# A change to a kernel

A Trainium2 kernel in raw Bass. Each change is traced through the code before it is run; then its result is given, and at the end why.

## The inputs

From the reference program:

~~~python
D_MODEL = 1024
BATCH = 1
SEQ = 2048
DEPTH = 1
DEC_BATCH = 1
DEC_SEQ = 64
PAST_LEN = 128
CHUNK = 64
MIX_WIDTH = D_MODEL
ATTN_WIDTH = MIX_WIDTH // 2
POOL_WIDTH = MIX_WIDTH - ATTN_WIDTH
HEAD_DIM = 64
N_HEADS = ATTN_WIDTH // HEAD_DIM
POOL_WINDOWS = (2, 4, 8, 16)
N_POOL_GROUPS = len(POOL_WINDOWS)
POOL_GROUP = POOL_WIDTH // N_POOL_GROUPS
POOL_HIST = max(POOL_WINDOWS) - 1
Q_BLOCK = 128
EPS = 1e-6
IN_COLS = 4 * ATTN_WIDTH + N_HEADS + 2 * POOL_WIDTH
kernel_name = "fox_pool_hybrid_stream_step"
_drawn_inputs = setup_inputs
def setup_inputs(seed: int = 0) -> dict:
    key = jax.random.key(seed)
    ks = jax.random.split(key, 20)
    f32 = jnp.float32
    D = D_MODEL
    nrm = lambda k, s: jax.random.normal(k, s, f32)
    return {
        "x_prompt": nrm(ks[0], (BATCH, SEQ, D)),
        "x_sample": nrm(ks[1], (DEC_BATCH, DEC_SEQ, D)),
        "c_prompt": nrm(ks[2], (BATCH, D)),
        "c_sample": nrm(ks[3], (DEC_BATCH, D)),
        "cache_k": nrm(ks[4], (DEPTH, DEC_BATCH, PAST_LEN, N_HEADS, HEAD_DIM)),
        "cache_v": nrm(ks[5], (DEPTH, DEC_BATCH, PAST_LEN, N_HEADS, HEAD_DIM)),
        "cache_logf": jax.nn.log_sigmoid(nrm(ks[6], (DEPTH, DEC_BATCH, PAST_LEN, N_HEADS)) + 2.0),
        "state_pool": nrm(ks[7], (DEPTH, DEC_BATCH, POOL_HIST, POOL_WIDTH)),
        "norm_g": 1.0 + 0.05 * nrm(ks[8], (DEPTH, D)),
        "w_ada": 0.3 * D ** -0.5 * nrm(ks[9], (DEPTH, D, 3 * D)),
        "b_ada": 0.02 * nrm(ks[10], (DEPTH, 3 * D)),
        "w_in": D ** -0.5 * nrm(ks[11], (DEPTH, D, IN_COLS)),
        "b_f": 0.1 * nrm(ks[12], (DEPTH, N_HEADS)),
        "w_pool": POOL_GROUP ** -0.5 * nrm(ks[13], (DEPTH, N_POOL_GROUPS, POOL_GROUP, POOL_GROUP)),
        "pool_scale": 1.0 + 0.1 * nrm(ks[14], (DEPTH, POOL_WIDTH)),
        "w_out": MIX_WIDTH ** -0.5 * nrm(ks[15], (DEPTH, MIX_WIDTH, D)),
        "final_g": 1.0 + 0.05 * nrm(ks[16], (D,)),
    }
def setup_inputs(seed=0):
    import zlib
    import numpy as np
    out = dict(_drawn_inputs(seed))
    spreads = {}
    factors = {'cache_k': 8.0, 'cache_v': 8.0, 'cache_logf': 8.0, 'state_pool': 8.0, 'pool_scale': 7.873}
    for name, (base, spread) in spreads.items():
        noise = np.random.default_rng([zlib.crc32(name.encode()), seed]).standard_normal(out[name].shape)
        drawn = base * np.exp(spread * noise) if base else spread * noise
        out[name] = __import__('jax').numpy.asarray(drawn.astype(out[name].dtype))
    for name, factor in factors.items():
        out[name] = (out[name] * factor).astype(out[name].dtype)
    return out
~~~

## The kernel

This version passes the check below. Parts that the changes do not touch are left out, as marked.

~~~python
from contextlib import ExitStack
import concourse.bass as bass
from concourse import mybir
F32 = mybir.dt.float32
F32R = mybir.dt.float32r
BF16 = mybir.dt.bfloat16
ALU = mybir.AluOpType
ACT = mybir.ActivationFunctionType
AX = mybir.AxisListType.X
P = 128
D = 1024
KT = D // P
SEQ = 2048
DEC = 64
# ... lines 15 to 20 left out
HIST = 15
A = 512
T = SEQ + DEC
TC = T + PAST
NQ = SEQ // P
# ... lines 26 to 33 left out
ROW_CP, ROW_CS, ROW_G, ROW_B, ROW_PS, NROWS = 0, 8, 16, 24, 48, 52
class Scope(ExitStack):
    def __init__(self, nc, tag):
        super().__init__()
        self.nc, self.tag = nc, tag
    def sb(self, name, shape, dt=F32):
        return self.enter_context(self.nc.sbuf_tensor(f"{self.tag}_{name}", shape, dt))
    def ps(self, name, shape, dt=F32):
        return self.enter_context(self.nc.psum_tensor(f"{self.tag}_{name}", shape, dt))
    def sem(self, name):
        return self.enter_context(self.nc.semaphore(f"{self.tag}_{name}"))
def raw(x):
    return x.bitcast(F32)
# ... lines 47 to 58 left out
        self.j, self.slot, self.turn = j, j % slots, j // slots
# ... lines 60 to 68 left out
ACC_RING, M_RING, F_RING, ROW_RING, HL_RING, D_RING = 5, 3, 2, 2, 2, 2
# ... lines 70 to 127 left out
K_CHUNKS = [ch.i for ch in TILE_CHUNKS if ch.tile.kind == "K"]
def stage_project(nc, io, keep, dram):
    ODD = [1.0 / n for n in (15, 13, 11, 9, 7, 5, 3)]
    NM = NT * HEADS
# ... lines 132 to 138 stand in the diff
            al = a.sb("al", [P, KT, T])
        hhi = s.sb("hhi", [P, KT, T], F32R)
        hlo = s.sb("hlo", [P, KT, T], F32R)
        st = s.sb("st", [P, 6, NT])
        sc = s.sb("silu", [P, 2 * KT])
        one_b = s.sb("one_b", [P, KT])
        fx = s.sb("fx", [P, HEADS, NT])
        lf = s.sb("lf", [P, NT + 1, HEADS])
        bfb = s.sb("bfb", [P, HEADS])
        pastf = s.sb("pastf", [P, HEADS])
        spt = s.sb("spt", [P, GROUPS, HIST])
        utail = s.sb("utail", [P, 2, GROUPS, HIST])
# ... lines 151 to 163 stand in the diff
            wraw = b.sb("wraw", [P, KT, P])
            whi, wlo = [None] * 2, [None] * 2
            for n in range(2):
                whi[n] = b.sb(f"whi{n}", [P, KT, P], F32R)
# ... lines 168 to 175 left out
            with Scope(nc, "fgt") as f:
# ... lines 177 to 181 left out
            gsc = b.sb("gsc", [P, T])
            sa = b.sb("sa", [P, HIST + 512])
            sb_ = b.sb("sb", [P, HIST + 512])
            dhi = [b.sb(f"dhi{n}", [P, 512], F32R) for n in range(D_RING)]
            dlo = [b.sb(f"dlo{n}", [P, 512], F32R) for n in range(D_RING)]
        with Scope(nc, "vps") as a:
            xps = [a.ps(f"xps{n}", [P, D]) for n in range(2)]
            with Scope(nc, "ada") as b:
                ada = [b.ps(f"acc{n}", [P, 512]) for n in range(4)]
            vps = [a.ps(f"vps{n}", [P, 2, 512]) for n in range(2)]
        acc = [s.ps(f"acc{n}", [P, 512]) for n in range(ACC_RING)]
# ... lines 193 to 202 stand in the diff
        v_out = [s.sem(f"v_out{n}") for n in range(2)]
        vs_out = [s.sem(f"vs_out{n}") for n in range(2)]
        names = ("wt_in", "wt_hi", "wt_lo", "full", "free_a", "free_d", "split_hi", "kf_ok", "m_done", "m_free", "wp_in", "wp_ok",
                 "early_ok", "ck_in", "sp_in", "f_step", "f_exp", "f_ok", "f_hi", "f_part", "f_out",
                 "d_step", "d_ok", "z_hi", "z_lo", "fill")
        (wt_in, wt_hi, wt_lo, full, free_a, free_d, split_hi, kf_ok, m_done, m_free, wp_in, wp_ok,
         early_ok, ck_in, sp_in, f_step, f_exp, f_ok, f_hi, f_part, f_out,
         d_step, d_ok, z_hi, z_lo, fill) = (s.sem(f"t_{n}") for n in names)
        of_out = [s.sem(f"of_out{n}") for n in range(F_RING)]
        row_out = [s.sem(f"row_out{n}") for n in range(ROW_RING)]
        hl_out = [s.sem(f"hl_out{n}") for n in range(HL_RING)]
        cols, ident = keep["cols"], keep["ident"]
        rows = ah[0:NROWS, KT - 1, 528:528 + P]
# ... lines 216 to 224 stand in the diff
        GATE_SLOT = (GATE_AT + 2) % 2
        ITEMS = NT + 1
        block = s.enter_context(nc.Block())
        def rows_of(t):
            return DEC if t == NQ else P
        def token_rows(name, t):
            return io[f"{name}_prompt"][0, 0, t * P:(t + 1) * P] if t < NQ else io[f"{name}_sample"][0, 0]
        def turn_slot(t):
            return t % 2 if t < GATE_AT + 2 else (t + 1) % 2
        def v_slot(t):
            return (t + 1) % 2
        def v_uses(t):
            return (t + 1) // 2
        def split_slots(t, even):
            v = vs[:, v_slot(t), :, :].rearrange("p (a g e) c -> p a g e c", a=2, e=2)
# ... lines 240 to 243 left out
        def v_full_of(t):
            return vf[:, v_slot(t), :].rearrange("p (a c) -> p a c", a=2)
        def u_pieces(c0, n):
            prompt = min(n, max(0, SEQ - c0))
            pieces = [(HIST + c0, 0, prompt)] if prompt else []
            return pieces + ([(U_DEC + HIST + c0 + prompt - SEQ, prompt, n - prompt)] if prompt < n else [])
        def k_blocks(ch):
            end = min(ch.n, SEQ - ch.c0)
# ... lines 252 to 277 left out
        def m_wait(eng, sem, key, ahead):
            eng.wait_ge(sem, M_USES[key].j + ahead)
        def store_v(sp, t):
            n, b = rows_of(t), v_slot(t)
            sp.wait_ge(vf_ok, t + 1)
            sp.dma_start(token_rows("v", t).rearrange("s h d -> s (h d)"), vf[0:n, b, :]).then_inc(v_out[b], 16)
            sp.wait_ge(vlo_ok, t + 2)
            sp.dma_start(dram["v"][t, 0:n, :], raw(vs[0:n, b, :, :]).rearrange("p h c -> p (h c)")).then_inc(vs_out[b], 16)
# ... lines 286 to 291 left out
        def store_chunk(sp, ch):
            t, cs = ch.tile, slice(ch.c0, ch.c0 + ch.n)
            if t.split:
                use = HL_USES[ch.i]
                name = "k" if t.kind == "K" else "q"
                sp.wait_ge(free_d, SPLIT_CHUNKS.index(ch.i) + 1)
                sp.dma_start(dram[name][t.g, 0, :, cs], raw(ohi[use.slot][:, 0:ch.n])).then_inc(hl_out[use.slot], 16)
                sp.dma_start(dram[name][t.g, 1, :, cs], raw(olo[use.slot][:, 0:ch.n])).then_inc(hl_out[use.slot], 16)
            elif t.kind == "AG":
                use = F_USES[ch.i]
                sp.wait_ge(free_a, PLAIN_CHUNKS.index(ch.i) + 1)
                sp.dma_start(dram["ag"][t.g, :, cs], of[use.slot][:, 0:ch.n]).then_inc(of_out[use.slot], 16)
        @block.sync
        def _(sp):
            small = [("c_prompt", ROW_CP, KT), ("c_sample", ROW_CS, KT), ("norm_g", ROW_G, KT),
                     ("b_ada", ROW_B, 24), ("pool_scale", ROW_PS, GROUPS)]
            for name, r, n in small:
                sp.dma_start(rows[r:r + n, :], io[name].rearrange("a (k p) -> (a k) p", p=P)).then_inc(rows_in, 16)
            for k in range(KT):
                sp.dma_start(slab[:, k, :], wada[:, k, 0:2 * D]).then_inc(ada_in[k], 16)
            for n, k in enumerate((slice(0, 4), slice(4, 8))):
# ... lines 313 to 325 stand in the diff
            for t in range(NT):
                if t == GATE_AT:
                    sp.wait_ge(g_ok, 2)
                    sp.dma_start(dram["gate"][:, :], grow).then_inc(g_out, 16)
# ... lines 330 to 332 left out
            sp.wait_ge(v_full, NT)
            sp.dma_start(of[F_USES["cache"].slot][:, :], io["cache_k"][0, 0].rearrange("s h d -> s (h d)")).then_inc(ck_in, 16)
            sp.dma_start(of[F_USES["state"].slot][0:HIST, :], io["state_pool"][0, 0]).then_inc(sp_in, 16)
            for kind, x in PROJECT_EVENTS:
# ... lines 337 to 341 left out
                elif kind == "state":
                    use = HL_USES["cache"]
                    m_wait(sp, m_free, ("cache", 0), 1)
                    for part, src in enumerate((ohi, olo)):
                        sp.dma_start(dram["k"][:, part, :, T:TC].rearrange("g p c -> p g c"),
                                     raw(src[use.slot][:, :]).rearrange("p (g c) -> p g c", g=PAIRS)).then_inc(hl_out[use.slot], 16)
# ... lines 348 to 350 left out
                    sp.dma_start(sa[:, 0:GROUPS * P].rearrange("p (g c) -> p g c", g=GROUPS),
                                 io["w_pool"][0].rearrange("g c d -> c g d")).then_inc(wp_in, 16)
                elif kind == "f_turn":
                    sp.wait_ge(f_ok, 1)
                    sp.dma_start(io["logf_prompt"][0, 0].rearrange("(t p) h -> p t h", p=P), lf[:, 0:NQ, :]).then_inc(f_out, 16)
                    sp.dma_start(io["logf_sample"][0, 0], lf[0:DEC, NQ, :]).then_inc(f_out, 16)
# ... lines 357 to 373 left out
                elif kind == "z":
# ... lines 375 to 377 left out
                    for part, src in enumerate((ohi, olo)):
                        sp.dma_start(dram["z"][part, PAIRS + g, :, p0:p0 + w], raw(src[use.slot][:, 0:w])).then_inc(hl_out[use.slot], 16)
                elif kind == "tails":
                    use = ROW_USES["tails", x]
                    m_wait(sp, m_free, ("tails", x), 1)
                    dst = io["pool_prompt"][0, 0] if x == 0 else io["pool_sample"][0, 0]
                    sp.dma_start(dst, row[use.slot][0:HIST, :]).then_inc(row_out[use.slot], 16)
# ... lines 385 to 387 left out
            for n in range(2):
                sp.wait_ge(hl_out[n], 32 * sum(1 for v in HL_USES.values() if v.slot == n))
                sp.wait_ge(of_out[n], 16 * sum(1 for k, v in F_USES.items() if v.slot == n and k not in ("cache", "state")
                                               and TILE_CHUNKS[k].tile.kind == "AG"))
                sp.wait_ge(row_out[n], 16 * sum(row_dmas(k) for k, v in ROW_USES.items() if v.slot == n))
        @block.gpsimd
        def _(pool):
            pool.memset(ident[:, :], 0.0).then_inc(const, 1)
            pool.memset(keep["mask"][:, :], 0.0).then_inc(const, 1)
            pool.memset(one[:, :], 1.0).then_inc(const, 1)
            pool.wait_ge(const, 3)
            pool.affine_select(out=ident[:, :], in_=ident[:, :], compare_op=ALU.not_equal, fill=1.0, base=0,
                               pattern=[[-1, P]], channel_multiplier=1).then_inc(const, 1)
            pool.affine_select(out=keep["mask"][:, :], in_=keep["mask"][:, :], compare_op=ALU.is_ge, fill=MASKED,
                               base=0, pattern=[[-1, P]], channel_multiplier=1).then_inc(const, 1)
            pool.affine_select(out=tri[:, :], in_=one[:, :], compare_op=ALU.is_ge, fill=0.0,
# ... lines 404 to 410 stand in the diff
            for t in range(NT):
                n = rows_of(t)
                pool.wait_ge(hi_ok, t + 1)
                pool.tensor_tensor(hlo[:, :, t * P:t * P + n], hf[:, t % 2, :].rearrange("p (k c) -> p k c", k=KT)[:, :, 0:n],
                                   raw(hhi[:, :, t * P:t * P + n]), ALU.subtract).then_inc(lo_ok, 1)
            for t in TILES:
                pool.wait_ge(wt_hi, t.n + 1)
                pool.tensor_tensor(wlo[t.n % 2][:, :, :], wraw[:, :, :], raw(whi[t.n % 2][:, :, :]),
                                   ALU.subtract).then_inc(wt_lo, 1)
        @block.tensor
        def _(pe):
            def turn(t):
                n, b = rows_of(t), turn_slot(t)
                pe.wait_ge(xn_ok, t + 1)
                if t == GATE_AT + 2:
                    pe.wait_ge(hf_ok, KT * t)
                elif t == GATE_AT + 3:
                    pe.wait_ge(g_ok, 2)
                elif t >= 2:
                    pe.wait_ge(hf_ok, KT * (t - 1))
                for k in range(KT):
# ... lines 432 to 443 stand in the diff
                pe.wait_ge(lo_ok, t + 1)
                if t >= 2:
                    pe.wait_ge(vlo_ok, t)
                ts = slice(t * P, t * P + n)
                for k in range(KT):
                    if t == 0:
                        pe.wait_ge(w_lo, k + 1)
                    for h, w in ((hhi, vhi_w), (hhi, vlo_w), (hlo, vhi_w)):
                        for half, (a0, a1) in enumerate(V_HALF):
                            mm = pe.matmul(vps[t % 2][0:n, half, 0:a1 - a0], h[:, k, ts], w[:, k, a0:a1],
                                           start=(k == 0 and h is hhi and w is vhi_w), stop=(k == KT - 1 and h is hlo))
                mm.then_inc(v_full, 1)
# ... lines 456 to 474 stand in the diff
                if t + 2 < NT:
                    turn(t + 2)
                value(t)
            for kind, x in PROJECT_EVENTS:
# ... lines 479 to 482 left out
                if kind == "chunk":
# ... lines 484 to 487 left out
                    if before in SPLIT_CHUNKS:
                        pe.wait_ge(free_d, SPLIT_CHUNKS.index(before) + 1)
                    elif before >= 0:
                        pe.wait_ge(free_a, PLAIN_CHUNKS.index(before) + 1)
                    out, cs = acc[x.i % ACC_RING][:, 0:x.n], slice(x.c0, x.c0 + x.n)
                    if x.i == ACC_RING - 1:
                        pe.wait_ge(vlo_ok, ITEMS)
                    for k in range(KT):
                        pe.matmul(out, w[0][:, k, :], hhi[:, k, cs], start=(k == 0), stop=False)
                        pe.matmul(out, w[1][:, k, :], hhi[:, k, cs], start=False, stop=False)
                        mm = pe.matmul(out, w[0][:, k, :], hlo[:, k, cs], start=False, stop=(k == KT - 1))
                    mm.then_inc(full, 1)
                elif kind == "cache":
                    pe.wait_ge(ck_in, 16)
                    pe.wait_ge(vlo_ok, ITEMS)
                    src = of[F_USES["cache"].slot]
                    for g in range(PAIRS):
                        mm = pe.transpose(bank[:, g * P:(g + 1) * P], src[:, g * P:(g + 1) * P], ident[:, :])
                    mm.then_inc(m_done, 1)
                elif kind == "state":
                    pe.wait_ge(sp_in, 16)
                    src = of[F_USES["state"].slot]
                    for g in range(GROUPS):
                        mm = pe.transpose(bank[:, 16 * g:16 * g + HIST], src[0:HIST, g * P:(g + 1) * P], ident[0:HIST, 0:HIST])
                    mm.then_inc(m_done, 1)
                elif kind == "f_sum":
                    pe.wait_ge(f_ok, 2)
                    NF = NQ * HEADS
                    for out, l, c in ((bank[:, 0:NF], lf[:, 0:NQ, :].rearrange("p t h -> p h t"), cum[:, 0:NQ, :].rearrange("p t h -> p h t")),
                                      (bank[:, NF:NF + 2 * HEADS], lf[:, NQ:NQ + 2, :], cum[:, NQ:NQ + 2, :])):
                        pe.matmul(out, tri[:, :], l, start=True, stop=False)
                        mm = pe.matmul(out, one[:, :], c, start=False, stop=True)
# ... lines 520 to 524 left out
                elif kind == "k_rows":
                    pe.wait_ge(kf_ok, K_CHUNKS.index(x.i) + 1)
                    src = of[F_USES[x.i].slot]
                    for b, (o, n) in enumerate(k_blocks(x)):
                        mm = pe.transpose(bank[0:n, b * P:(b + 1) * P], src[:, o:o + n], ident[:, :])
# ... lines 530 to 538 left out
                elif kind == "tails":
                    pe.wait_ge(d_ok, NP * GROUPS)
                    for g in range(GROUPS):
                        mm = pe.transpose(bank[0:HIST, g * P:(g + 1) * P], utail[:, x, g, :], ident[:, :])
                    mm.then_inc(m_done, 1)
        @block.scalar
        def _(act):
# ... lines 546 to 553 left out
            def square(t):
                n = rows_of(t)
                act.wait_ge(x_in[t % 2], 16 * (t // 2 + 1))
                if t >= 1:
                    act.wait_ge(sq, t)
                act.activation(junk[0:n, :], xt[0:n, t % 2, :], ACT.Square, accum_out=st[0:n, 0, t:t + 1]).then_inc(sq, 1)
            def root(t):
                n = rows_of(t)
                act.wait_ge(var, 2 * t + 2)
                act.activation(st[0:n, 3, t:t + 1], st[0:n, 2, t:t + 1], ACT.Sqrt).then_inc(rs, 1)
            def norm(t):
                n = rows_of(t)
                if t >= 2:
                    act.wait_ge(xturn, t - 1)
                act.wait_ge(nr, 3 * t + 3)
                act.activation(xn[0:n, t % 2, :], xt[0:n, t % 2, :], ACT.Copy, scale=st[0:n, 5, t:t + 1]).then_inc(xn_ok, 1)
                load_x(t + 2)
            def high(t):
# ... lines 572 to 575 left out
                act.activation(hhi[:, :, t * P:t * P + n], hf[:, t % 2, :].rearrange("p (k c) -> p k c", k=KT)[:, :, 0:n],
                               ACT.Copy).then_inc(hi_ok, 1)
            def values(t):
                n, b = rows_of(t), v_slot(t)
                if t >= 0:
                    src = vps[t % 2][0:n, :, 0:HALF]
                    act.wait_ge(v_full, t + 1)
                    if t >= 1:
                        act.wait_ge(v_out[b], 16 * (v_uses(t) - (b == 0)))
                    act.activation(v_full_of(t)[0:n], src, ACT.Copy).then_inc(vf_ok, 1)
                else:
                    act.wait_ge(cv_in, 16)
                    src = v_full_of(t)
                if t >= 1:
                    act.wait_ge(vs_out[b], 16 * v_uses(t))
# ... lines 591 to 596 stand in the diff
                    act.wait_ge(full, NCH * (n - 1))
                act.activation(whi[n % 2][:, :, :], wraw[:, :, :], ACT.Copy).then_inc(wt_hi, 1)
            load_x(0)
# ... lines 600 to 618 stand in the diff
            high(0)
            values(-1)
            for t in range(NT):
                if t + 3 < NT:
                    norm(t + 3)
                if t + 1 < NT:
                    high(t + 1)
                if t + 4 < NT:
                    square(t + 4)
# ... lines 628 to 634 stand in the diff
            for kind, x in PROJECT_EVENTS:
                if kind == "weights":
                    weights(x)
                elif kind == "chunk":
                    t, src = x.tile, acc[x.i % ACC_RING][:, 0:x.n]
                    act.wait_ge(full, x.i + 1)
                    if t.kind in ("K", "AG"):
# ... lines 642 to 645 left out
                        elif before is not None and TILE_CHUNKS[before].tile.kind == "K":
                            m_wait(act, m_done, ("k_rows", before), 1)
                        elif before is not None:
                            act.wait_ge(of_out[use.slot], of_ags(use))
                    if t.kind == "K":
                        act.activation(of[use.slot][:, 0:x.n], src, ACT.Copy).then_inc(kf_ok, 1)
# ... lines 652 to 659 left out
                    elif t.kind == "U":
                        if x.c == 0 and t.g >= 1:
                            act.wait_ge(d_ok, NP * t.g)
                        for to, a0, n in u_pieces(x.c0, x.n):
                            last = act.activation(u[:, to:to + n], src[:, a0:a0 + n], ACT.Copy)
                        last.then_inc(free_a, 1)
                    if t.split:
                        use = HL_USES[x.i]
                        if use.turn:
                            act.wait_ge(hl_out[use.slot], 32 * use.turn)
                        act.activation(ohi[use.slot][:, 0:x.n], src, ACT.Copy, scale=SCALE if t.kind == "Q" else 1.0).then_inc(split_hi, 1)
# ... lines 671 to 688 left out
        def _(dve):
            def stats(t):
                n = rows_of(t)
                r = [st[0:n, i, t:t + 1] for i in range(6)]
                dve.wait_ge(sq, t + 1)
                dve.tensor_scalar(r[1], r[0], 1.0 / D, EPS, ALU.mult, ALU.add).then_inc(var, 1)
                dve.wait_ge(var, 2 * t + 1)
                dve.reciprocal(r[2], r[1]).then_inc(var, 1)
                dve.wait_ge(rs, t + 1)
                dve.tensor_scalar(r[4], r[3], r[3], r[1], ALU.mult, ALU.mult).then_inc(nr, 1)
                dve.wait_ge(nr, 3 * t + 1)
                dve.tensor_scalar(r[5], r[4], -0.5, 1.5, ALU.mult, ALU.add).then_inc(nr, 1)
                dve.wait_ge(nr, 3 * t + 2)
                dve.tensor_scalar(r[5], r[5], r[3], None, ALU.mult).then_inc(nr, 1)
# ... lines 703 to 713 left out
            def lows(t):
# ... lines 715 to 717 left out
                if t >= 0:
                    last = dve.tensor_tensor(fx[0:n, :, t], vps[t % 2][0:n, 0, HALF:HALF + HEADS], bfb[0:n, :], ALU.add)
                if t == NT - 1:
                    last.then_inc(f_step, 1)
                for d, x, hi in zip(split_slots(t, False), heads(src), split_slots(t, True)):
                    last = dve.tensor_tensor(d[0:n], x, raw(hi[0:n]), ALU.subtract)
                last.then_inc(vlo_ok, 1)
            def pool_part(g, p):
# ... lines 726 to 732 left out
                dve.wait_ge(free_a, PLAIN_CHUNKS.index(NCH * tile_of["U", g] + chunk) + 1)
# ... lines 734 to 741 left out
                while n < win_n:
                    dst = bufs[0]
                    step(dve.tensor_tensor(dst[:, 2 * n - 1:end], src[:, 2 * n - 1:end], src[:, n - 1:end - n], ALU.add))
                    src, n, bufs = dst, 2 * n, bufs[::-1]
# ... lines 746 to 749 left out
                step(dve.scalar_tensor_tensor(out=d, in0=src[:, HIST:end], scalar=1.0 / win_n, in1=here[:, HIST:end],
                                              op0=ALU.mult, op1=ALU.subtract))
                if p == NP - 1:
                    dve.tensor_copy(utail[:, 0, g, :], u[:, SEQ:SEQ + HIST])
# ... lines 754 to 757 left out
                dve.tensor_tensor(dlo[i % D_RING][:, 0:w], d, raw(dhi[i % D_RING][:, 0:w]), ALU.subtract).then_inc(d_ok, 1)
                dve.wait_ge(d_ok, i + 1)
            d_count = [0]
            tile_of = {(t.kind, t.g): t.n for t in TILES}
            dve.wait_ge(turned, 1)
# ... lines 763 to 784 stand in the diff
            dve.wait_ge(ab, 4)
            modulate(0)
            stats(3)
            modulate(1)
            lows(-1)
            dve.wait_ge(small_in, 32)
            dve.tensor_copy(lf[:, NT, :], pastf[:, :]).then_inc(f_ok, 1)
# ... lines 792 to 806 stand in the diff
            def step(ins):
                nonlocal count
                count += 1
                ins.then_inc(f_step, 1)
# ... lines 811 to 818 left out
            step(dve.tensor_scalar(q, e, 2.0, None, ALU.add))
# ... lines 820 to 823 left out
            for c in ODD:
                step(dve.scalar_tensor_tensor(out=q, in0=q, scalar=c, in1=sq_, op0=ALU.add, op1=ALU.mult))
            step(dve.scalar_tensor_tensor(out=q, in0=q, scalar=1.0, in1=e, op0=ALU.add, op1=ALU.mult))
            step(dve.scalar_tensor_tensor(out=lf[:, 0:NT, :], in0=q.rearrange("p (h t) -> p t h", t=NT), scalar=-2.0,
                                          in1=mn.rearrange("p (h t) -> p t h", t=NT), op0=ALU.mult, op1=ALU.add))
            for h in range(HEADS):
                last = dve.tensor_tensor_scan(cum[:, 1:NQ, h], one[:, 0:NQ - 1], lf[:, 0:NQ - 1, h], 0.0, ALU.mult, ALU.add)
            last.then_inc(f_ok, 1)
            for kind, x in PROJECT_EVENTS:
                if kind == "chunk" and x.tile.split:
                    use = HL_USES[x.i]
                    dve.wait_ge(split_hi, SPLIT_CHUNKS.index(x.i) + 1)
                    dve.scalar_tensor_tensor(out=olo[use.slot][:, 0:x.n], in0=acc[x.i % ACC_RING][:, 0:x.n],
                                             scalar=SCALE if x.tile.kind == "Q" else 1.0, in1=raw(ohi[use.slot][:, 0:x.n]),
                                             op0=ALU.mult, op1=ALU.subtract).then_inc(free_d, 1)
# ... lines 839 to 850 left out
                elif kind == "f_turn":
                    bank = mps[M_USES["f_turn", 0].slot]
                    dve.wait_ge(f_hi, 2)
                    for n, ps in ((0, slice(0, P)), (1, slice(0, 2 * HEADS))):
# ... lines 855 to 857 left out
                        last = dve.scalar_tensor_tensor(out=fr[ps, 2, n, :], in0=src, scalar=-1.0, in1=hi, op0=ALU.mult, op1=ALU.add)
# ... lines 859 to 906 left out
        self.index, self.head, self.groups = index, head, groups
        self.rows = slice(4 * groups[0], 4 * groups[-1] + 4)
        self.pair, self.e = divmod(head, 2)
# ... lines 910 to 917 left out
        self.step, self.c, self.row, self.m, self.part, self.w0, self.n = step, c, row, m, part, w0, n
# ... lines 919 to 926 left out
        self.step, self.q0, self.width, self.cols = step, q0, width, slice(q0, q0 + width)
# ... lines 928 to 1053 left out
def stage_finish(nc, io, keep, dram):
    KQ = DH + 4
    NB, NU, NO = len(BLOCKS), len(UNITS), len(OUTS)
    with Scope(nc, "att") as s:
# ... lines 1058 to 1135 left out
        def load_qk(sp, h):
            pair, e = divmod(h, 2)
# ... lines 1138 to 1250 left out
        def _(pe):
            for kind, x in ORDER["PE"]:
                st = x.step
                h, e = st.head, st.e
                if kind == "score":
# ... lines 1256 to 1265 left out
                    mm = pe.matmul(bank[0:x.m, 0:x.n], qb[e][:, q], kb[e][:, k], start=False, stop=not x.last)
                    if x.last:
                        mm = pe.matmul(bank[0:x.m, x.mask0:x.mask0 + x.m], keep["identb"][0:x.m, 0:x.m],
                                       keep["mask"][0:x.m, 0:x.m], start=False, stop=True)
                    mm.then_inc(s_full, 1)
                elif kind == "turn":
# ... lines 1272 to 1276 left out
                    if x.dec:
                        mm = pe.transpose(bank[0:x.keys, 0:DEC], weights(st, NQ, x.w0, x.keys), keep["ident"][0:DEC, 0:DEC])
                    else:
                        for t in range(x.skip // P, 4):
                            mm = pe.transpose(bank[:, t * P:(t + 1) * P], weights(st, 4 * x.c + t, x.w0, P),
                                              keep["ident"][:, :])
                    mm.then_inc(t_full, 1)
                elif kind == "value":
# ... lines 1285 to 1294 left out
                    for part in (whi, wlo):
                        mm = pe.matmul(bank[:, x.skip:x.width], vt[e][0:x.keys, x.tile, :],
# ... lines 1297 to 1301 left out
            for t, n in enumerate(W):
# ... lines 1303 to 1307 left out
                for k, halves_ in turns:
                    if t == 0:
                        pe.wait_ge(w_lo, k + 1)
                    for m in halves_:
                        cols = slice(m * 512, (m + 1) * 512)
# ... lines 1313 to 1315 left out
                        mm = pe.matmul(out, zl[b][:, k, 0:n], o_hi[:, k, cols], start=False, stop=(k == KT - 1))
# ... lines 1317 to 1319 left out
        def _(act):
# ... lines 1321 to 1350 left out
            for t, n in enumerate(W):
# ... lines 1352 to 1359 left out
                dst = io["y_prompt"][0, t * P:t * P + n, :] if t < NQ else io["y_sample"][0]
# ... lines 1361 to 1364 left out
        def _(dve):
# ... lines 1366 to 1408 left out
            for t, n in enumerate(W):
                b = t % 2
                which = 0 if t < NQ else 1
                for m in range(2):
                    cols = slice(m * 512, (m + 1) * 512)
# ... lines 1414 to 1416 left out
                for m in range(2):
                    cols = slice(m * 512, (m + 1) * 512)
# ... lines 1419 to 1439 left out
        def _(pool):
            for out in OUTS:
                if out.step.e == 0:
                    continue
                pair, cols = out.step.pair, out.cols
# ... lines 1445 to 1468 left out
def build(nc, io):
    dram = {n: nc.dram_tensor(f"scratch_{n}", s, F32, kind="Internal").ap() for n, s in _SCRATCH.items()}
    with Scope(nc, "keep") as s:
        keep = {
            "ident": s.sb("ident", [P, P]), "identb": s.sb("identb", [P, P], BF16), "mask": s.sb("mask", [P, P], BF16),
            "cols": s.sb("cols", [P, NROWS]),
            "shift": s.sb("shift", [P, KT, 2]), "scale": s.sb("scale", [P, KT, 2]),
# ... lines 1476 to 1478 left out
def kernel(**inputs):
# ... lines 1480 to 1483 left out
    arrays, io = {}, {}
    for name in _IN:
        a = np.ascontiguousarray(inputs[name])
        arrays[f"in_{name}"] = a
        io[name] = nc.dram_tensor(f"in_{name}", a.shape, mybir.dt.from_np(a.dtype), kind="ExternalInput").ap()
    for name, shape in _OUT:
        io[name] = nc.dram_tensor(f"out_{name}", shape, F32, kind="ExternalOutput").ap()
# ... lines 1491 to 1493 left out
~~~

## The check

Each version is built for the chip and then run in the instruction-level simulator with its race detector on. The run must end, and the outputs must be finite and agree with the reference within bounds. A version can fail by a data race, a semaphore race, a deadlock, NaN or inf, wrong values, a read of memory that it has not written, or a refusal by the build. The simulator fills memory that was never written with NaN and refuses most reads of bytes that still belong to an earlier tile.

## Change 1, to the kernel above

~~~diff
--- before.py
+++ after.py
@@ -132,7 +132,9 @@
     VC = A + HEADS
     HALF = A // 2
     V_HALF = ((0, HALF + HEADS), (HALF + HEADS, VC))
-    GATE_AT = 3
+    GATE_AT = 5
+    GATE_SLICES = (2, 2, 2, 1, 1)
+    POOL_SLABS = (1, 3)
     with Scope(nc, "prj") as s:
         with Scope(nc, "ini") as a:
             ah = a.sb("ah", [P, KT, T])
@@ -151,13 +153,19 @@
         early = s.sb("early", [P, GROUPS, HIST + 1])
         one = s.sb("one", [P, P])
         tri = s.sb("tri", [P, P])
+        c4 = s.sb("c4", [P, KT, 4], F32R)
+        mcol = s.sb("mcol", [P, 2, KT, 4])
         with Scope(nc, "val") as a:
             xt = a.sb("xt", [P, 2, D])
             xn = a.sb("xn", [P, 2, D])
+            with Scope(nc, "shi") as b:
+                slab_hi = [b.sb("hi0", [P, 2 * D], F32R)]
             hf = a.sb("hf", [P, 2, D])
             vhi_w = a.sb("vhi_w", [P, KT, VC], F32R)
             vlo_w = a.sb("vlo_w", [P, KT, VC], F32R)
             junk = a.sb("junk", [P, D], BF16)
+            with Scope(nc, "shi1") as b:
+                slab_hi.append(b.sb("hi1", [P, 2 * D], F32R))
             vf = a.sb("vf", [P, 2, 512])
             vs = a.sb("vs", [P, 2, HEADS, P], F32R)
         with Scope(nc, "til") as b:
@@ -193,10 +201,12 @@
         mps = [s.ps(f"mps{n}", [P, 512]) for n in range(M_RING)]
         names = ("rows_in", "const", "turned", "cols_ok", "silu_ok", "m_full", "m_row", "m_col", "ab", "g_in", "gb_in",
                  "g_full", "g_ok", "g_out", "small_in", "w_hi", "w_lo", "sq", "var", "rs", "nr", "xn_ok", "xturn", "hf_ok",
-                 "hi_ok", "lo_ok", "v_full", "vf_ok", "vhi_ok", "vlo_ok", "cv_in")
+                 "hi_ok", "lo_ok", "v_full", "vf_ok", "vhi_ok", "vlo_ok", "cv_in", "c_hi", "c_lo", "c_zero", "c_wide",
+                 "s_hi", "s_lo", "s_plo", "s_used", "m_sum", "gs_hi", "gs_lo", "g_low", "g_sum")
         (rows_in, const, turned, cols_ok, silu_ok, m_full, m_row, m_col, ab, g_in, gb_in,
          g_full, g_ok, g_out, small_in, w_hi, w_lo, sq, var, rs, nr, xn_ok, xturn, hf_ok,
-         hi_ok, lo_ok, v_full, vf_ok, vhi_ok, vlo_ok, cv_in) = (s.sem(n) for n in names)
+         hi_ok, lo_ok, v_full, vf_ok, vhi_ok, vlo_ok, cv_in, c_hi, c_lo, c_zero, c_wide,
+         s_hi, s_lo, s_plo, s_used, m_sum, gs_hi, gs_lo, g_low, g_sum) = (s.sem(n) for n in names)
         ada_in = [s.sem(f"ada_in{k}") for k in range(KT)]
         vw_in = [s.sem(f"vw_in{k}") for k in range(2)]
         x_in = [s.sem(f"x_in{n}") for n in range(2)]
@@ -216,9 +226,11 @@
         slab = al[:, :, 0:2 * D]
         graw = ah[:, :, D:2 * D]
         vraw = ah[:, :, 0:VC]
-        mrow = al[0:2, 0, 0:2 * D]
+        mrow = al[0:4, 0, 0:2 * D]
         grow = ah[0:2, 0, D:2 * D]
-        gate_b = al[0:2, 1, D:2 * D]
+        c34 = hhi[:, :, 7 * P:7 * P + 34]
+        g_tmp = ah[0:2, 1, D:2 * D]
+        gate_b = [x[0:2, :, SEQ:T] for x in (al, ah)]
         pair = sc[:, :].rearrange("p (w k) -> p k w", w=2)
         win = io["w_in"][0].rearrange("(k p) n -> p k n", p=P)
         wada = io["w_ada"][0].rearrange("(k p) n -> p k n", p=P)
@@ -313,13 +325,16 @@
                 sp.dma_start(vraw[:, k, 0:HALF], win[:, k, COL_V:COL_V + HALF]).then_inc(vw_in[n], 16)
                 sp.dma_start(vraw[:, k, HALF:HALF + HEADS], win[:, k, COL_F:COL_F + HEADS]).then_inc(vw_in[n], 16)
                 sp.dma_start(vraw[:, k, HALF + HEADS:VC], win[:, k, COL_V + HALF:COL_V + A]).then_inc(vw_in[n], 16)
-            sp.dma_start(vf[:, v_slot(-1), :], io["cache_v"][0, 0].rearrange("s h d -> s (h d)")).then_inc(cv_in, 16)
             sp.dma_start(bfb[:, :], io["b_f"][0].partition_broadcast(P)).then_inc(small_in, 16)
             sp.dma_start(pastf[:, :], io["cache_logf"][0, 0]).then_inc(small_in, 16)
             for k in range(0, KT, 2):
                 sp.dma_start(graw[:, k:k + 2, :], wada[:, k:k + 2, 2 * D:]).then_inc(g_in, 16)
             sp.wait_ge(m_full, 1)
-            sp.dma_start(gate_b, io["b_ada"][:, 2 * D:].partition_broadcast(2)).then_inc(gb_in, 16)
+            sp.dma_start(vf[:, v_slot(-1), :], io["cache_v"][0, 0].rearrange("s h d -> s (h d)")).then_inc(cv_in, 16)
+            for n in range(2):
+                bias = io["b_ada"][:, 2 * D + n * 512:2 * D + (n + 1) * 512]
+                for r in range(2):
+                    sp.dma_start(gate_b[n][r:r + 1], bias.rearrange("a (k c) -> a k c", k=KT)).then_inc(gb_in, 16)
             b = v_slot(-1)
             sp.wait_ge(vlo_ok, 1)
             sp.dma_start(dram["v"][NT, :, :], raw(vs[:, b, :, :]).rearrange("p h c -> p (h c)")).then_inc(vs_out[b], 16)
@@ -404,7 +419,11 @@
                                base=0, pattern=[[1, P]], channel_multiplier=-1).then_inc(const, 1)
             pool.wait_ge(const, 6)
             pool.tensor_copy(keep["identb"][:, :], ident[:, :]).then_inc(const, 1)
+            pool.memset(raw(c34), 0.0).then_inc(c_zero, 1)
             pool.memset(fx[:, :, :], 0.0).then_inc(fill, 1)
+            for n, k in enumerate(POOL_SLABS):
+                pool.wait_ge(s_hi, k + 1)
+                pool.tensor_tensor(hlo[:, k, 0:2 * D], slab[:, k, :], raw(slab_hi[k % 2][:, :]), ALU.subtract).then_inc(s_plo, 1)
             for g, w in enumerate(WINDOWS):
                 for t in range(HIST + 1):
                     pool.memset(early[:, g, t:t + 1], w / min(t + 1, w)).then_inc(early_ok, 1)
@@ -432,12 +451,15 @@
                     mm = pe.transpose(xps[b][:, k * P:k * P + n], xn[0:n, t % 2, k * P:(k + 1) * P], ident[0:n, 0:n])
                 mm.then_inc(xturn, 1)
             def gate():
-                pe.wait_ge(g_in, 64)
+                pe.wait_ge(c_wide, 2)
                 pe.wait_ge(hf_ok, KT * (GATE_AT + 1))
-                for n in range(2):
-                    for k in range(KT):
-                        mm = pe.matmul(xps[GATE_SLOT][0:2, n * 512:(n + 1) * 512], pair[:, k, :], graw[:, k, n * 512:(n + 1) * 512],
-                                       start=(k == 0), stop=(k == KT - 1))
+                for k in range(KT):
+                    pe.wait_ge(gs_lo, k + 1)
+                    for part in (hlo, hhi):
+                        for n in range(2):
+                            mm = pe.matmul(xps[GATE_SLOT][0:34, n * 512:(n + 1) * 512], c34[:, k, :],
+                                           part[:, k, D + n * 512:D + (n + 1) * 512],
+                                           start=(k == 0 and part is hlo), stop=(k == KT - 1 and part is hhi))
                 mm.then_inc(g_full, 1)
             def value(t):
                 n = rows_of(t)
@@ -456,19 +478,25 @@
             pe.wait_ge(rows_in, 80)
             pe.wait_ge(const, 4)
             pe.transpose(ada[0][:, 0:NROWS], rows[:, :], ident[0:NROWS, 0:NROWS]).then_inc(turned, 1)
-            pe.wait_ge(silu_ok, 1)
+            pe.wait_ge(c_lo, 1)
             for k in range(KT):
-                pe.wait_ge(ada_in[k], 16)
+                pe.wait_ge(s_hi, k + 1)
                 for n in range(4):
-                    mm = pe.matmul(ada[n][0:2, :], pair[:, k, :], slab[:, k, n * 512:(n + 1) * 512],
-                                   start=(k == 0), stop=(k == KT - 1))
-            mm.then_inc(m_full, 1)
-            turn(0)
+                    pe.matmul(ada[n][0:4, :], c4[:, k, :], slab_hi[k % 2][:, n * 512:(n + 1) * 512], start=(k == 0), stop=False)
+                if k in POOL_SLABS:
+                    pe.wait_ge(s_plo, POOL_SLABS.index(k) + 1)
+                else:
+                    pe.wait_ge(s_lo, k + 1 - sum(x < k for x in POOL_SLABS))
+                for n in range(4):
+                    mm = pe.matmul(ada[n][0:4, :], c4[:, k, :], hlo[:, k, n * 512:(n + 1) * 512], start=False, stop=(k == KT - 1))
+                mm.then_inc(m_full if k == KT - 1 else s_used, 1)
+                if k == KT - 3:
+                    turn(0)
+            turn(1)
             pe.wait_ge(m_row, 4)
             for n in range(2 * KT):
-                mm = pe.transpose(ada[0][:, 2 * n:2 * n + 2], mrow[:, n * P:(n + 1) * P], ident[0:2, 0:2])
+                mm = pe.transpose(ada[0][:, 4 * n:4 * n + 4], mrow[:, n * P:(n + 1) * P], ident[0:4, 0:4])
             mm.then_inc(m_col, 1)
-            turn(1)
             for t in range(NT):
                 if t == GATE_AT:
                     gate()
@@ -591,6 +619,11 @@
                 for d, x in zip(split_slots(t, True), heads(src)):
                     last = act.activation(d[0:n], x, ACT.Copy)
                 last.then_inc(vhi_ok, 1)
+            def gate_high(t):
+                if t == 0:
+                    act.wait_ge(g_in, 64)
+                for k in range(sum(GATE_SLICES[:t]), sum(GATE_SLICES[:t + 1])):
+                    act.activation(hlo[:, k, D:2 * D], graw[:, k, :], ACT.Copy).then_inc(gs_hi, 1)
             def weights(n):
                 act.wait_ge(wt_in, 16 * (n + 1))
                 if n >= 2:
@@ -600,19 +633,31 @@
             load_x(1)
             act.wait_ge(cols_ok, 1)
             act.activation(sc[:, :], cols[:, ROW_CP:ROW_CP + 2 * KT], ACT.Silu).then_inc(silu_ok, 1)
-            for t in range(2):
-                square(t)
-                root(t)
-                norm(t)
-            square(2)
-            root(2)
+            act.wait_ge(silu_ok, 1)
+            act.activation(c4[:, :, 0:2], pair, ACT.Copy).then_inc(c_hi, 1)
+            for k in range(KT):
+                act.wait_ge(ada_in[k], 16)
+                if k >= 2:
+                    act.wait_ge(s_used, k - 1)
+                act.activation(slab_hi[k % 2][:, :], slab[:, k, :], ACT.Copy).then_inc(s_hi, 1)
+                if k in (1, 3, 5):
+                    square(k // 2)
+                if k in (2, 4, 6):
+                    root(k // 2 - 1)
+                if k in (2, 4):
+                    norm(k // 2 - 1)
+            act.wait_ge(c_zero, 1)
+            act.wait_ge(c_lo, 1)
+            act.activation(c34[:, :, 0:2], raw(c4[:, :, 0:2]), ACT.Copy).then_inc(c_wide, 1)
+            act.activation(c34[:, :, 32:34], raw(c4[:, :, 2:4]), ACT.Copy).then_inc(c_wide, 1)
             for k in range(KT):
                 if k % 4 == 0:
                     act.wait_ge(vw_in[k // 4], 48)
+                if k == KT // 2:
+                    act.wait_ge(m_full, 1)
+                    for n in range(2):
+                        act.activation(mrow[:, n * 512:(n + 1) * 512], ada[n][0:4, :], ACT.Copy).then_inc(m_row, 1)
                 act.activation(vhi_w[:, k, :], vraw[:, k, :], ACT.Copy).then_inc(w_hi, 1)
-            act.wait_ge(m_full, 1)
-            for n in range(2):
-                act.activation(mrow[:, n * 512:(n + 1) * 512], ada[n][0:2, :], ACT.Copy).then_inc(m_row, 1)
             norm(2)
             square(3)
             root(3)
@@ -628,7 +673,14 @@
                     root(t + 4)
                 if t == NT - 2:
                     weights(0)
+                if t == GATE_AT:
+                    act.wait_ge(g_full, 1)
+                    for n in range(2):
+                        cs = slice(n * 512, (n + 1) * 512)
+                        act.activation(g_tmp[:, cs], xps[GATE_SLOT][32:34, cs], ACT.Copy).then_inc(g_low, 1)
                 values(t)
+                if t < GATE_AT:
+                    gate_high(t)
             act.wait_ge(f_step, 3)
             act.activation(lx[:, 1, :], lx[:, 0, :], ACT.Exp, scale=-1.0).then_inc(f_exp, 1)
             mixed = 0
@@ -763,22 +815,33 @@
             dve.tensor_copy(cols[:, :], ada[0][:, 0:NROWS]).then_inc(cols_ok, 1)
             dve.wait_ge(cols_ok, 1)
             dve.tensor_scalar(one_b[:, :], cols[:, ROW_B + KT:ROW_B + 2 * KT], 1.0, None, ALU.add).then_inc(ab, 1)
-            stats(0)
-            stats(1)
-            stats(2)
+            dve.wait_ge(c_hi, 1)
+            dve.tensor_tensor(c4[:, :, 2:4], pair, raw(c4[:, :, 0:2]), ALU.subtract).then_inc(c_lo, 1)
             for k in range(KT):
+                if k not in POOL_SLABS:
+                    dve.wait_ge(s_hi, k + 1)
+                    dve.tensor_tensor(hlo[:, k, 0:2 * D], slab[:, k, :], raw(slab_hi[k % 2][:, :]), ALU.subtract).then_inc(s_lo, 1)
+                if k in (2, 4, 6):
+                    stats(k // 2 - 1)
+            for k in range(KT):
+                if k == KT // 2:
+                    dve.wait_ge(m_full, 1)
+                    for n in range(2, 4):
+                        dve.tensor_copy(mrow[:, n * 512:(n + 1) * 512], ada[n][0:4, :]).then_inc(m_row, 1)
                 dve.wait_ge(w_hi, k + 1)
                 dve.tensor_tensor(vlo_w[:, k, :], vraw[:, k, :], raw(vhi_w[:, k, :]), ALU.subtract).then_inc(w_lo, 1)
-            dve.wait_ge(m_full, 1)
-            for n in range(2, 4):
-                dve.tensor_copy(mrow[:, n * 512:(n + 1) * 512], ada[n][0:2, :]).then_inc(m_row, 1)
             dve.wait_ge(ab, 1)
             dve.wait_ge(m_col, 1)
-            cps = ada[0][:, 0:4 * KT].rearrange("p (a k w) -> p a k w", a=2, w=2)
+            dve.tensor_copy(mcol[:, :, :, :], ada[0][:, 0:8 * KT].rearrange("p (a k w) -> p a k w", a=2, w=4)).then_inc(m_sum, 1)
             wide = [P, KT, 2]
-            dve.tensor_tensor(keep["shift"][:, :, :], cps[:, 0], cols[:, ROW_B:ROW_B + KT].unsqueeze(2).broadcast_to(wide),
+            dve.wait_ge(m_sum, 1)
+            for a, dst in enumerate((keep["shift"], keep["scale"])):
+                dve.tensor_tensor(dst[:, :, :], mcol[:, a, :, 0:2], mcol[:, a, :, 2:4], ALU.add).then_inc(m_sum, 1)
+            dve.wait_ge(m_sum, 3)
+            dve.tensor_tensor(keep["shift"][:, :, :], keep["shift"][:, :, :], cols[:, ROW_B:ROW_B + KT].unsqueeze(2).broadcast_to(wide),
                               ALU.add).then_inc(ab, 1)
-            dve.tensor_tensor(keep["scale"][:, :, :], cps[:, 1], one_b[:, :].unsqueeze(2).broadcast_to(wide), ALU.add).then_inc(ab, 1)
+            dve.tensor_tensor(keep["scale"][:, :, :], keep["scale"][:, :, :], one_b[:, :].unsqueeze(2).broadcast_to(wide),
+                              ALU.add).then_inc(ab, 1)
             dve.wait_ge(ab, 3)
             dve.tensor_tensor(keep["scale"][:, :, :], keep["scale"][:, :, :],
                               cols[:, ROW_G:ROW_G + KT].unsqueeze(2).broadcast_to(wide), ALU.mult).then_inc(ab, 1)
@@ -792,15 +855,25 @@
             for t in range(NT):
                 if t == GATE_AT:
                     dve.wait_ge(g_full, 1)
-                    dve.wait_ge(gb_in, 16)
+                    dve.wait_ge(gb_in, 64)
                     for n in range(2):
                         cs = slice(n * 512, (n + 1) * 512)
-                        dve.tensor_tensor(grow[:, cs], xps[GATE_SLOT][0:2, cs], gate_b[:, cs], ALU.add).then_inc(g_ok, 1)
+                        dve.tensor_tensor(grow[:, cs].rearrange("p (k c) -> p k c", k=KT),
+                                          xps[GATE_SLOT][0:2, cs].rearrange("p (k c) -> p k c", k=KT), gate_b[n], ALU.add).then_inc(g_sum, 1)
+                    dve.wait_ge(g_sum, 2)
+                    for n in range(2):
+                        cs = slice(n * 512, (n + 1) * 512)
+                        dve.wait_ge(g_low, n + 1)
+                        dve.tensor_tensor(grow[:, cs], grow[:, cs], g_tmp[:, cs], ALU.add).then_inc(g_ok, 1)
                 if t + 4 < NT:
                     stats(t + 4)
                 if t + 2 < NT:
                     modulate(t + 2)
                 lows(t)
+                if t < GATE_AT:
+                    for k in range(sum(GATE_SLICES[:t]), sum(GATE_SLICES[:t + 1])):
+                        dve.wait_ge(gs_hi, k + 1)
+                        dve.tensor_tensor(hhi[:, k, D:2 * D], graw[:, k, :], raw(hlo[:, k, D:2 * D]), ALU.subtract).then_inc(gs_lo, 1)
             x = fx[:, :, :].rearrange("p h t -> p (h t)")
             ax, e, sq_, q, mn = (lx[:, i, :] for i in range(5))
             count = 1
~~~

### Trace

1. Hunks, in order.
- GATE_AT goes 3→5; GATE_SLICES and POOL_SLABS are new.
- SBUF: new `c4` and `mcol`, plus `hi0` and `hi1` in nested scopes inside `val`.
- New semaphores c_hi … g_sum.
- Views: `mrow` gets 4 rows; `c34`, `g_tmp` and the `gate_b` pair are new.
- SP: the cache_v load moves behind m_full; four bias DMAs raise gb_in to 64.
- Pool: memset of `c34`, and low parts of slabs 1 and 3.
- PE: `gate` on split operands with 34 output rows; the ada loop on split slabs; turn(0) and turn(1) moved; 4-wide transposes.
- ACT: new `gate_high`, interleaved startup, mrow copies moved, and a g_low block at t == GATE_AT placed before `values(t)`.
- DVE: c4 low parts, slab low parts, mrow copies moved, mcol sums, gate addition in two steps (g_sum, then g_ok), gate low parts.

2. Memory. `ah` and `al` are allocated in scope `ini`; after it closes, `hhi` and `hlo` take the same two 67584-byte ranges. So slab = al[:, :, 0:2048] is hlo's bytes, and graw is hhi columns 1024:2048. `hi0` (8192 B) is followed by `hf` (8192 B) in the same place. `hi1` (8192 B) lies over vf (4096 B) and vs slot 0 (4096 B).
Space: hhi+hlo 135168; val 8192·3+16640·2+2048+4096+8192 = 72192; the small `s` tensors 3688; c4+mcol 128+256 = 384; printed keep tensors 1360. The sum is 212792 of about 208 KiB. It fits only narrowly, before any padding or unseen keep entries. The growth is only 384 bytes. Lines 1476-1478 are left out, so the exact total stays open, and the printed lines show no overflow.

3. Does a slab_hi slot get overwritten early? For k=2, ACT waits s_used 1, which PE posts after slab 0's second matmul group. PE had waited s_lo 1 before that group, so DVE's read of hi0 is also over. k=3 waits s_used 2, and PE waited s_plo 1 for slab 1. k=7 waits s_used 6. The s_lo targets for k = 0,2,4,5,6,7 are 1,2,3,4,5,6, matching DVE's six increments; s_plo reaches 2. `act.wait_ge(s_used, k - 1)` closes this.

4. Can startup stall? ACT k=1 runs square(0). ACT k=2 posts s_hi 3, then root(0) waits var 2. DVE k=2 has s_hi 3 and sq 1, so it posts var 2; root posts rs 1; DVE posts nr 3; norm(0) posts xn_ok 1. Trips 4 and 6 behave alike. PE's turn(0) after k=5 needs xn_ok 1, which is already issued. m_full needs only slab work that every queue issues before waiting on m_full. It closes.

5. Are hi1 and hi0 free for their successors? The cache_v DMA into vf slot 0 follows `sp.wait_ge(m_full, 1)`, and m_full comes after the last low-part wait and the last matmul. The first hf write, modulate(0), follows DVE's waits on m_full and m_col. Both close.

6. mrow: ACT copies ada[0] and ada[1], DVE ada[2] and ada[3], all after m_full and in different banks. PE waits m_row 4 and then writes 16·4 = 64 columns of ada[0]; mcol reads 8·KT = 64. Shapes agree, and the additions recombine columns 0:2 and 2:4.

7. c34 is hhi columns 896:930, clear of vraw (0:520), rows (528:656) and graw (1024:). The first overwrite is high(7), whose input modulate(7) sits on DVE at t=5 after g_full. gate_b occupies columns 2048:2112, with 8·64 = 512 values and 4·16 = 64 increments. Both are in order.

8. Gate operands: the slices end at 2,4,6,7,8, so all eight gs_lo are issued by t=4. PE's gate at t=5 needs gs_lo 8, hf_ok 48 and c_wide 2. DVE has issued modulates up to 6, so gate completes. GATE_SLOT = 7 % 2 = 1, freed by modulate(5).

9. Do ACT and DVE collide in the xps banks? ACT reads partitions 32:34 and DVE reads 0:2. The Trainium skill's PSUM page places collisions per bank and 32-partition quadrant, and measured different quadrants of one bank as clean. No conflict there.

10. Who posts g_low, and what stands before it? On DVE at t=5 the gate block comes first: g_full 1, gb_in 64, two additions, g_sum 2, then `dve.wait_ge(g_low, n + 1)`. Only after that block does `if t + 4 < NT: stats(t + 4)` issue stats(9).
On ACT at t=5 the order is norm(8), high(6), square(9), `root(t + 4)` = root(9), then `if t == GATE_AT:` with the g_low copies.
Root(9) holds `act.wait_ge(var, 2 * t + 2)`, which is var ≥ 20.

11. Can var already be 20? Each `stats` adds 2. Before the loop stats 0,1,2,3 ran; trips t=0..4 add stats 4..8. That is nine calls, so var = 18. No other printed instruction increments var. The missing two increments are in stats(9), behind DVE's wait for g_low 1.

12. Does ACT reach root(9)? norm(8) needs nr 27, supplied by stats(8) at t=4, and xturn 7, supplied by turn(6) in PE's t=4. high(6) reads hf of tile 6, from modulate(6) at DVE t=4. square(9) uses the load issued in norm(7). ACT therefore arrives at root(9) and stops. DVE does the g_sum additions and stops at g_low ≥ 1. ACT needs var 20 from DVE, and DVE needs g_low 1 from ACT.
The line counts place root(t + 4) directly after square(t + 4) in the same `if`, with only the t == NT-2 weights branch between it and the g_low block. No other engine increments either semaphore. In the earlier version DVE's gate block waited only on g_full and gb_in, so no such cycle existed.

13. Remaining places: turn(7) waits hf_ok 56, already supplied. turn(8) waits g_ok 2 and would join the stall. SP waits g_ok 2 at t=5 and joins too.

14. Weighing: the ACT/DVE cycle at t=5 is met on every schedule, since both queues issue in program order. The tight space total is the only earlier risk, and it is not shown to fail. The forecast is a deadlock: ACT in root(9) on var ≥ 20, DVE on g_low ≥ 1.

Verdict before the run: it deadlocks (chance of passing: 3 in 100).

### Result

The version deadlocked.

~~~text
DeadlockException: Deadlock detected!
simulate(): machine quiescent with 43 timeline(s) still parked — deadlock:
  core 0 I-106: parked on SemWait { wait: SyncWait { sync_type: semaphore, id: 112, ant_name: Some("prj_g_ok"), wait_mode: sem_ge_imm, wait_value: Some(2), wait_reg: None }, receive_overhead_ns: 0 }
  core 0 I-1205: parked on SemWait { wait: SyncWait { sync_type: semaphore, id: 112, ant_name: Some("prj_g_ok"), wait_mode: sem_ge_imm, wait_value: Some(2), wait_reg: None }, receive_overhead_ns: 29 }
  core 0 I-4795: parked on SemWait { wait: SyncWait { sync_type: semaphore, id: 118, ant_name: Some("prj_var"), wait_mode: sem_ge_imm, wait_value: Some(20), wait_reg: None }, receive_overhead_ns: 8 }
[cut]
~~~

## Trying a fix

Step 10 found it, with step 11's count: the prj_var wait for 20 is root(9) on ACT, while the two prj_g_ok waits for 2 are the followers of step 13. A repair must issue the g_low copies before root(9) and still after g_full. The message is cut.

~~~diff
--- before.py
+++ after.py
@@ -669,4 +669,9 @@
                 if t + 1 < NT:
                     high(t + 1)
+                if t == GATE_AT:
+                    act.wait_ge(g_full, 1)
+                    for n in range(2):
+                        cs = slice(n * 512, (n + 1) * 512)
+                        act.activation(g_tmp[:, cs], xps[GATE_SLOT][32:34, cs], ACT.Copy).then_inc(g_low, 1)
                 if t + 4 < NT:
                     square(t + 4)
@@ -674,9 +679,4 @@
                 if t == NT - 2:
                     weights(0)
-                if t == GATE_AT:
-                    act.wait_ge(g_full, 1)
-                    for n in range(2):
-                        cs = slice(n * 512, (n + 1) * 512)
-                        act.activation(g_tmp[:, cs], xps[GATE_SLOT][32:34, cs], ACT.Copy).then_inc(g_low, 1)
                 values(t)
                 if t < GATE_AT:
~~~

PE's gate needs only modulates and gate slices issued by trip 4, so g_full reaches ACT before square(9). Both g_low increments then let DVE finish the sum and reach stats(9), which supplies var 20. No count, size or operand changes. The left-out waits of high(8) and the later reuse of the gate row's bytes were never reached; a race or deadlock there is the remaining risk, smaller than the likelihood of passing. Chance of passing: 85 in 100.

The patched version passed the check.

The run confirms that the order removes the cycle and that no second fault follows in the simulator; the patched version was not run on a chip. It cures the fault and keeps the split gate. ACT now issues square(9) and root(9) behind g_full. "must issue the g_low copies before root(9)" is too strong: DVE's `stats(t + 4)` could move ahead of its gate block. The forecast's "needs only" omits c_wide 2, posted before the loop.

## Why change 1 failed

A wait blocks everything behind it in its own engine's program. The rule comes from the code: each side's missing increments lay behind the other side's wait. The printed part of the message shows ACT's wait on var but not DVE's wait on g_low; that side is read from the code, and the pass after only the g_low copies moved bears it out. Before the change DVE's gate block waited for no copy made by ACT in the same trip, so the look-ahead `stats` calls could always follow it. A chip would hang too, since the Trainium skill's debugging page names unsatisfiable semaphore waits as a cause (not run).

The trace in hindsight. The forecast was right, and steps 10 to 12 decided it. Step 4 is false in "Trips 4 and 6 behave alike": trip 6 has stats(2) and root(2) but no norm, since the code says `if k in (2, 4)`. The same step's "m_full needs only slab work" is also too narrow: PE runs turn(0) between slabs 5 and 6, so m_full also needs xn_ok 1, and the slab work of ACT and DVE is interleaved with square, root, norm and stats. Neither slip blocks startup, because all of these are issued before any queue they depend on waits for m_full.

The recounted sums hold: 212792 bytes of the listed tensors, s_lo targets 1 to 6, gb_in 64.

Step 2 left the exact total open over left-out lines. The runs settle that doubt, and the patched version's pass settles the startup, slot-reuse and gate-operand doubts for the simulator. Step 12 used the left-out head of `high`, and the reported wait on var bears out that ACT got past it.

To carry over. When a change adds a wait between two in-order engine programs that already wait on each other, count the semaphores at that point and check that the signal it needs does not stand behind a wait whose missing increments come only after the new wait, directly or through other engines. In a loop that works ahead, such a wait may belong to a later item.
